# A change to a kernel

A Trainium2 kernel in raw Bass. Each change is traced through the code before it is run; then its result is given, and at the end why.

## The inputs

From the reference program:

~~~python
D_MODEL = 1024
BATCH = 1
SEQ = 512
DEPTH = 2
GRID_W = 64
CTX_LEN = 256
POOL_W = 256
POOL_WINDOWS = (2, 4, 8, 16)
POOL_GROUP = POOL_W // len(POOL_WINDOWS)
CONV_W = 256
CONV_K = 31
DIFF_W = 256
DIFF_HEADS = 4
DIFF_DH = DIFF_W // (2 * DIFF_HEADS)
NA_W = 256
NA_HEADS = 4
NA_DH = NA_W // NA_HEADS
NA_ROWS = 8
NA_COLS = 16
D_MIX = POOL_W + CONV_W + DIFF_W + NA_W
D_FF = 2816
N_MOD = 9
ROPE_BASE = 10000.0
EPS = 1e-6
LN_EPS = 1e-5
Q_BLOCK = 128
NEG_INF = -1e30
OFF_POOL = 0
OFF_CONV = OFF_POOL + POOL_W
OFF_DIFF = OFF_CONV + 2 * CONV_W
OFF_NA = OFF_DIFF + 3 * DIFF_W
D_IN = OFF_NA + 3 * NA_W
kernel_name = "hybrid_parallel_mixer_dit_block"
_drawn_inputs = setup_inputs
def setup_inputs(seed: int = 0) -> dict:
    key = jax.random.key(seed)
    ks = jax.random.split(key, 23)
    nrm = lambda k, shape, s: jax.random.normal(k, shape, jnp.float32) * s
    L, D = DEPTH, D_MODEL
    return {
        'x': nrm(ks[0], (BATCH, SEQ, D), 1.0),
        'c': nrm(ks[1], (BATCH, D), 1.0),
        'ctx': nrm(ks[2], (BATCH, CTX_LEN, D), 1.0),
        'c_ctx': nrm(ks[3], (D,), 1.0),
        'w_mod': nrm(ks[4], (L, D, N_MOD * D), 0.5 * D ** -0.5),
        'b_mod': nrm(ks[5], (L, N_MOD * D), 0.02),
        'g_norm': 1.0 + nrm(ks[6], (L, 3, D), 0.1),
        'ffn_in': nrm(ks[7], (L, 2, D, 2 * D_FF), D ** -0.5),
        'ffn_out': nrm(ks[8], (L, 2, D_FF, D), D_FF ** -0.5),
        'w_in': nrm(ks[9], (L, D, D_IN), D ** -0.5),
        'w_out': nrm(ks[10], (L, D_MIX, D), D_MIX ** -0.5),
        'pool_w': nrm(ks[11], (L, len(POOL_WINDOWS), POOL_GROUP, POOL_GROUP), POOL_GROUP ** -0.5),
        'pool_scale': 1.0 + nrm(ks[12], (L, POOL_W), 0.1),
        'conv_dw': nrm(ks[13], (L, CONV_K, CONV_W), CONV_K ** -0.5),
        'conv_dw_b': nrm(ks[14], (L, CONV_W), 0.02),
        'conv_ln_g': 1.0 + nrm(ks[15], (L, CONV_W), 0.1),
        'conv_ln_b': nrm(ks[16], (L, CONV_W), 0.02),
        'conv_pw': nrm(ks[17], (L, CONV_W, CONV_W), CONV_W ** -0.5),
        'conv_pw_b': nrm(ks[18], (L, CONV_W), 0.02),
        'diff_lambda': nrm(ks[19], (L, 4, DIFF_DH), 0.1),
        'diff_subln_g': 1.0 + nrm(ks[20], (L, 2 * DIFF_DH), 0.1),
        'na_rpb': nrm(ks[21], (L, NA_HEADS, 2 * NA_ROWS - 1, 2 * NA_COLS - 1), 0.1),
        'g_final': 1.0 + nrm(ks[22], (D,), 0.1),
    }
def setup_inputs(seed=0):
    import zlib
    import numpy as np
    out = dict(_drawn_inputs(seed))
    spreads = {}
    factors = {'pool_scale': 2.944,
     'conv_dw_b': 8.0,
     'conv_ln_g': 3.703,
     'conv_ln_b': 23.158,
     'conv_pw_b': 8.0,
     'diff_lambda': 5.851,
     'diff_subln_g': 3.66,
     'na_rpb': 45.157}
    for name, (base, spread) in spreads.items():
        noise = np.random.default_rng([zlib.crc32(name.encode()), seed]).standard_normal(out[name].shape)
        drawn = base * np.exp(spread * noise) if base else spread * noise
        out[name] = jnp.asarray(drawn.astype(out[name].dtype))
    for name, factor in factors.items():
        out[name] = (out[name] * factor).astype(out[name].dtype)
    return out
~~~

## The kernel

This version passes the check below. Parts that the changes do not touch are left out, as marked.

~~~python
import math
import numpy as np
import concourse.bass as bass
from concourse import mybir
F32 = mybir.dt.float32
F32R = mybir.dt.float32r
ALU = mybir.AluOpType
ACT = mybir.ActivationFunctionType
AX_X = mybir.AxisListType.X
P = 128
D = 1024
LAYERS = 2
LAT = 512
CTX = 256
TOK = LAT + CTX
# ... lines 16 to 27 left out
W = 256
WC = W // P
HEADS = 4
DH = 64
DIFF_DH = 32
EPS = 1e-6
# ... lines 34 to 38 left out
POOL_U, CONV_A, CONV_G, DIFF_Q, DIFF_K, DIFF_V, NA_Q, NA_K, NA_V = range(0, 18, 2)
# ... lines 40 to 59 left out
        self.name, self.layer, self.half, self.group = name, layer, half, group
        self.pairs, self.kc, self.tokens, self.first = pairs, kc, tokens, first
        self.next_kc = 0
        self.after_norm = name == "mix_in" or name == "up" and group == 0
def plan_phases():
    out, unit = [], 0
    def add(name, layer, half, group, pairs, kc, tokens):
# ... lines 67 to 72 left out
    for layer in range(LAYERS):
        last = layer == LAYERS - 1
# ... lines 75 to 102 left out
def attention_steps(with_ctx):
    out = []
    for pair in range(HEADS // 2):
        for t, c in [((0, 1), False), ((2, 3), False)] + [((0, 1), True)] * with_ctx:
            out += [("na", 2 * pair + odd, t, c, odd and t[0] == (0 if with_ctx else 2) and c == with_ctx) for odd in range(2)]
    for h in range(HEADS):
        tiles = [(t, False) for t in range(LAT // P)] + [(t, True) for t in range(CTX // P)] * with_ctx
        out += [("diff", h, (t,), c, n == len(tiles) - 1) for n, (t, c) in enumerate(tiles)]
# ... lines 111 to 124 left out
SPLIT_STEPS = (2, 8)
PAIR_PARTS = ((0, 2 * P, False), (2 * P, LAT, False), (LAT, TOK, True))
def value_jobs(with_ctx):
    jobs, at = [], 0
    for pair in range(HEADS // 2):
        for part in range(na_steps(with_ctx)):
# ... lines 131 to 144 left out
def z_segments(layer):
    if layer < LAYERS - 1:
        return [(0, 1, TOK), (1, 2, TOK), (2, 3, TOK), (3, NA_K // 2, TOK), (NA_K // 2, NA_V // 2, TOK), (NA_V // 2, Z_UNITS // 2, TOK)]
    return [(0, 1, LAT), (1, 2, LAT), (2, 3, LAT), (3, DIFF_K // 2, LAT), (DIFF_K // 2, NA_Q // 2, TOK),
            (NA_Q // 2, NA_K // 2, LAT), (NA_K // 2, NA_V // 2, TOK), (NA_V // 2, Z_UNITS // 2, TOK)]
SEMAPHORES = [
    *(f"mod_first{b}" for b in range(MOD_FIRST)), "qk_hi", "qk_lo", "stacked0", "stacked1", "cond", *(f"x_in{m}" for m in range(DC)), "first_in", "first_pad", "first_square", "first_sum", "first_rows", "first_turn", "first_scale", "first_hi", "mod_quads", "mod_turned", "mod_diagonal", "quadsum",
# ... lines 152 to 155 left out
    "early_done", "updated", "normed0", "normed1", "affine", "y_hi", "y_lo", "scale_ready", "gates_ready",
    "rope_tables", "rope_step", "rope_done", "lam_in", "lam_exp", "lam_step", "lam_ready",
    "zeros", "conv_u", "conv_acc", "conv_mean", "conv_cent", "conv_sq", "conv_var", "conv_sqrt",
# ... lines 159 to 165 stand in the diff
    def __init__(self, engine, sems):
        self.engine, self.sems, self.n = engine, sems, {}
    def wait(self, name, more=1):
        self.n[name] = self.n.get(name, 0) + more
        self.engine.wait_ge(self.sems[name], self.n[name])
# ... lines 171 to 175 left out
def trunk(nc, xT, cond, w_mod, b_mod, gains, g_final, w_up, w_down, w_in, w_out, pool_w, conv_pw,
          conv_vec, conv_taps, lam_in, subln, rpb, consts, rope, pool_inv, masks, out):
    sems = {name: nc.alloc_semaphore(name) for name in SEMAPHORES}
    cursor = [((nc.sbuf_base + 31) // 32) * 32]
    def place(name, shape, dtype=F32, at=None):
        size = 4 * int(np.prod(shape[1:]))
        at = (at + 31) // 32 * 32 if at is not None else None
        if at is None:
            at = cursor[0]
            cursor[0] = at + (size + 31) // 32 * 32
        return nc.alloc_sbuf_tensor_at(name, shape, dtype, offset=at)
# ... lines 187 to 210 left out
    eps_t = place("eps_t", [P, 2])
    ones_r = place("ones_r", [P, P], F32R)
    ones = ones_r[:, :].bitcast(F32)
    ident = place("ident", [P, P])
    pairsum = place("pairsum", [P, P])
    at_backward = cursor[0]
    backward = place("backward", [P, P])
    backward_r = place("backward_r", [P, P], F32R, at=at_backward)
    mask = place("mask", [P, 2, GRID_W])
# ... lines 220 to 226 stand in the diff
    rsum = place("rsum", [P, 8])
    nrsum = place("nrsum", [P, 8])
    pick = place("pick", [P, 3, P])
    warm = place("warm", [P, 3])
    at_act = cursor[0]
    act_buf = place("act_buf", [P, TOK])
    hid_buf = place("hid_buf", [P, TOK])
    at_sq = cursor[0]
    sq = [place(f"sq{s}", [P, TOK]) for s in range(2)]
    normed = [sq[0], act_buf, sq[1], hid_buf]
    at_rstd = cursor[0]
# ... lines 238 to 247 left out
    at_h = cursor[0]
    h_hi = place("h_hi", [P, FG, TOK], F32R)
    h_lo = place("h_lo", [P, FG, TOK], F32R)
    assert cursor[0] <= nc.sbuf_usable_end, cursor[0]
# ... lines 252 to 257 left out
    e_more = place("e_more", [P, 4, TOK], at=at_h + 4 * Z_UNITS * TOK)
    v_sb = place("v_sb", [P, TOK // P, 2 * W], at=at_y + 4 * chunk)
    e_sb = place("e_sb", [P, 4, TOK], at=at_y + 8 * chunk)
# ... lines 261 to 266 stand in the diff
    at_free = at_h + 4 * Z_UNITS * TOK
    conv_u = place("conv_u", [P, WC, CONV_LEN], at=at_free)
    pool_a = place("pool_a", [P, POOL_LEN], at=at_free + 4 * WC * CONV_LEN)
# ... lines 270 to 276 left out
    qk_hi = [place(f"qk_hi{i}", [P, TOK], F32R, at=at)
             for i, at in enumerate(at_h + (NA_V + c) * chunk for c in (0, 0, 1, 1))]
    na_hi = [place(f"na_hi{i}", [P, TOK], F32R, at=at_act + i * chunk) for i in range(2)]
    na_lo = [place(f"na_lo{i}", [P, TOK], F32R, at=at_h + (c + 1) * chunk) for i, c in enumerate((NA_Q, NA_K))]
# ... lines 281 to 284 left out
    stacks = [[place(f"stack{h}{i}", [P, TOK], F32R, at=at) for i, at in enumerate(tiles)] for h, tiles in enumerate(places)]
    mixed = [z[:, POOL_U, :], z[:, POOL_U + 1, :], z[:, CONV_A, :], z[:, CONV_G, :],
             z[:, DIFF_V, :], z[:, DIFF_V + 1, :], z[:, NA_Q, :], z[:, NA_Q + 1, :]]
    ps = nc.alloc_psum_tensor("ps", [P, 8 * 512], F32)
    slot = [ps[:, 0:1024], ps[:, 1024:2048]]
    turn = ps[:, 2048:3072]
    outs = ps[:, 3072:4096]
    roots = [turn[:, 0:LAT // 4], turn[:, LAT // 4:LAT // 2]]
    first_roots = [roots[0], outs[:, 1024 - LAT // 8:1024]]
    spread = [turn[:, LAT:2 * LAT], turn[:, LAT // 2:LAT]]
    mod_ps = outs[:, 0:2 * MOD_COLS // QUAD]
    mod_turn = outs[:, 2 * MOD_COLS:4 * MOD_COLS].rearrange("p (t c) -> p t c", t=2)
    first_ps = outs[:, 0:2 * MOD_COLS]
# ... lines 298 to 303 stand in the diff
            return e_sb[:, 2 * (k % 2) + s, :]
        return (e_sb, e_more)[j // 2 % 2][:, 2 * (j % 2) + s, :]
    def spans(tokens):
        return ((0, LAT), (LAT, TOK)) if tokens == TOK else ((0, LAT),)
# ... lines 308 to 339 left out
    def scores_before(layer):
        return sum(2 * len(attention_steps(n < LAYERS - 1)) for n in range(layer))
    def diff_scores(layer):
        return 2 * sum(s[0] == "diff" for s in attention_steps(layer < LAYERS - 1))
# ... lines 344 to 347 left out
    with nc.Block() as block:
        @block.sync
        def _(sp):
# ... lines 351 to 372 left out
                        sp.wait_ge(sems["scores"], scored + na_scores(layer))
                        sp.wait_ge(sems["stacked0"], 16 * 12 * (2 * layer + 1))
                        sp.wait_ge(sems["stacked1"], 16 * 12 * (2 * layer + 1))
                    if h == 3:
                        sp.wait_ge(sems["scores"], scored + na_scores(layer) + 2 * per_head)
# ... lines 378 to 423 left out
        def _(pool):
# ... lines 425 to 447 left out
            def mixer(layer, mods_before):
# ... lines 449 to 461 left out
                def step(instruction):
# ... lines 463 to 496 left out
                def mask_band(h):
                    m = mask[:, 1:2, :].to_broadcast([P, RPB_R - 1, GRID_W])
                    pool.tensor_tensor(bands[h][:, :, :], bands[h][:, :, :], m, ALU.add).then_inc(sems["band_masked"], 1)
                for h in range(HEADS - 1):
                    load_band(h)
                t.wait("band_raw", 16 * 2 * (HEADS - 1))
# ... lines 503 to 512 left out
                for k, (kind, h, tiles, ctx, last) in enumerate(steps):
                    if k == 0:
                        t.wait("band_raw", 16 * 2)
                        mask_band(HEADS - 1)
                    if k in SPLIT_STEPS:
                        part = SPLIT_STEPS.index(k)
                        for n_split in range(2):
                            qk_low(2 * part + n_split, 2 * n_split + part)
                    if k == SPLIT_STEPS[0] + 1:
                        for i, c in enumerate((NA_Q, NA_K)):
                            t.wait("na_hi")
                            w = LAT if c == NA_Q and layer == LAYERS - 1 else TOK
# ... lines 525 to 530 stand in the diff
                    factor = factor.to_broadcast([P, keys.stop - keys.start])
# ... lines 532 to 538 stand in the diff
            pool.wait_ge(sems[f"mod_first{MOD_FIRST - 1}"], 16)
            fetch_mod(MOD_FIRST, wait=False)
            fetched = MOD_FIRST + 1
# ... lines 542 to 555 left out
        def _(act):
# ... lines 557 to 568 left out
            def root(tokens, half, sums=roots):
                a, b, _ = halves(tokens)[half]
                q = (b - a) // 4
                t.wait("norm_sum")
                act.activation(rquads[half][:, 0:q], sums[half][:, 0:q], ACT.Sqrt, bias=eps_t[:, 0:1], scale=1.0 / D).then_inc(sems["norm_sqrt"], 1)
            def make_y(layer, norm, tokens, after=None, after_second=None):
# ... lines 575 to 577 left out
                for m in range(DC):
                    t.wait("normed0")
                    act.activation(y_hi[:, m, a:b], normed[m % 4][:, a:b], ACT.Identity,
                                   bias=mod_vec[:, k, shift + m:shift + m + 1]).then_inc(sems["y_hi"], 1)
# ... lines 582 to 584 left out
                for m in range(DC):
                    t.wait("normed1")
                    act.activation(y_hi[:, m, a:b], normed[m % 4][:, a:b], ACT.Identity,
                                   bias=mod_vec[:, k, shift + m:shift + m + 1]).then_inc(sems["y_hi"], 1)
# ... lines 589 to 717 left out
            def mix_in(p):
# ... lines 719 to 729 left out
                def conv_silu():
                    for c in range(WC):
                        t.wait("conv_norm")
                        act.activation(sq[c][:, 0:n], sq[c][:, 0:n], ACT.Silu, bias=cvecs[:, layer, 2, c:c + 1],
                                       scale=cvecs[:, layer, 1, c:c + 1]).then_inc(sems["conv_act"], 1)
                def body(i, tokens, func, ahead):
                    opening = isinstance(i, int) and i == 0
                    last = isinstance(i, int) and i == p.pairs - 1
# ... lines 738 to 760 left out
            def mixer(layer):
# ... lines 762 to 764 left out
                act.activation(lam[:, 2:4], lam[:, 0:2], ACT.Exp).then_inc(sems["lam_exp"], 1)
                def copy_values(k):
                    act.wait_ge(sems["v_turned"], layer * (TOK // P) + k + 1)
                    act.activation(v_sb[:, k, :], turn[:, 0:512], ACT.Copy).then_inc(sems["v_ready0"], 1)
# ... lines 769 to 771 left out
                def pool_scale():
                    for c in range(WC):
                        t.wait("pool_mm")
                        act.activation(z[:, POOL_U + c, 0:n], (turn, outs)[c][:, 0:n], ACT.Identity,
                                       scale=cvecs[:, layer, 4, c:c + 1]).then_inc(sems["pool_out"], 1)
                def conv_bias(c):
                    t.wait("conv_pw")
                    act.activation(z[:, CONV_A + 2 * c, 0:n], outs[:, 0:n], ACT.Identity,
                                   bias=cvecs[:, layer, 3, c:c + 1]).then_inc(sems["conv_out"], 1)
# ... lines 781 to 788 left out
                for n_job, (kind, h, part, first, n_iter) in enumerate(jobs):
                    c = 6 + h if kind == "na" else 4 + h // 2
# ... lines 791 to 793 left out
                def copy_out(c):
                    act.wait_ge(sems["pv"], jobs_before(layer) + done[c])
                    act.activation(mixed[c][:, 0:n], outs[:, 0:n], ACT.Copy).then_inc(sems["head_out"], 1)
                def exponentials(k, s):
                    kind, h, tiles, ctx, _ = steps[k]
                    keys = slice(LAT, TOK) if ctx else slice(0, TOK)
                    t.wait("neg_max")
                    free = k - 4 if k >= 4 and steps[k - 4][0] == "diff" else k - 2
                    if free >= 0 and (kind == "na" or steps[free][0] == "na" or free == k - 4):
# ... lines 803 to 810 stand in the diff
                    t.wait("turned")
                    if jobs_before(layer) + jobs_by(with_ctx, k):
                        act.wait_ge(sems["pv"], jobs_before(layer) + jobs_by(with_ctx, k))
                    if ctx:
                        act.activation(ctx_probs[hn][:, :, P * q:P * q + P],
                                       turn[:, 0:2 * P].rearrange("p (k q) -> p k q", q=P), ACT.Copy).then_inc(sems["probs_t"], 1)
                    else:
                        act.activation(probs_t[hn][:, :, P * q:P * q + P],
                                       turn[:, 0:TOK].rearrange("p (k q) -> p k q", q=P), ACT.Copy).then_inc(sems["probs_t"], 1)
                for k in range(len(steps) + 4):
                    turned = None if turned_at(steps, k) is None else steps[turned_at(steps, k)]
# ... lines 822 to 844 left out
                    if k == SPLIT_STEPS[0]:
# ... lines 846 to 849 left out
                        for i, c in enumerate((NA_Q, NA_K)):
                            w = n if c == NA_Q else TOK
                            act.activation(na_hi[i][:, 0:w], z[:, c + 1, 0:w], ACT.Copy).then_inc(sems["na_hi"], 1)
                    if k == SPLIT_STEPS[1]:
                        act.wait_ge(sems["stacked0"], 16 * 12 * (2 * layer + 1))
                        act.wait_ge(sems["stacked1"], 16 * 12 * (2 * layer + 1))
                        qk_hi_part(1)
# ... lines 857 to 863 stand in the diff
                        if copy_chunk < 6:
                            t.wait("head_out")
                            act.activation(act_buf[:, 0:n], mixed[copy_chunk][:, 0:n], ACT.Square).then_inc(sems["head_sq"], 1)
                            norm_at = k + 1
                        else:
                            t.skip("head_out")
# ... lines 870 to 872 left out
                act.wait_ge(sems["pv"], jobs_before(layer + 1) - 1)
                for n_made, m in enumerate(MIX_ORDER):
                    if n_made == DC // 2:
                        copy_out(MIX_ORDER[-1])
                        t.wait("head_out")
# ... lines 878 to 884 stand in the diff
                y_made[0] += DC
            for p, (b0, mods) in zip(PHASES, MOD_PLAN):
                if p.name == "up":
                    up(p, mods)
                elif p.name == "down":
# ... lines 890 to 892 left out
                elif p.name == "mix_in":
# ... lines 894 to 899 left out
        def _(dve):
# ... lines 901 to 909 left out
            def mod_block(b):
                dve.wait_ge(sems["mod_raw"], 16 * b - 16 * (MOD_FIRST - 1))
                for k in range(DC):
                    for tok in range(2):
# ... lines 914 to 916 left out
                        if k == 0:
                            ins = dve.tensor_scalar(mod_acc[:, tok, :], mod_raw[:, k, :], c, None, ALU.mult)
                        else:
                            ins = dve.scalar_tensor_tensor(mod_acc[:, tok, :], mod_raw[:, k, :], c, mod_acc[:, tok, :],
                                                           ALU.mult, ALU.add)
                        ins.then_inc(sems["mod_step"], 1)
# ... lines 923 to 925 left out
            def mod_quarters(b):
                dve.wait_ge(sems["mod_turned"], b - (MOD_FIRST - 1))
                dve.tensor_reduce(mod_quads[:, :], mod_turn[:, :, :].rearrange("p t (n q) -> p (t n) q", q=QUAD), AX_X,
                                  ALU.add).then_inc(sems["mod_quads"], 1)
            def mod_finish(b):
                dve.wait_ge(sems["mod_sum"], b - (MOD_FIRST - 1))
                dve.tensor_tensor(mod_diag[:, :, :], mod_ps.rearrange("p (n a) -> p n a", a=P // QUAD),
                                  quad_of[:, :].rearrange("p (n a) -> p n a", n=1).to_broadcast([P, 4, P // QUAD]),
                                  ALU.mult).then_inc(sems["mod_diagonal"], 1)
                dve.wait_ge(sems["mod_diagonal"], 2 * b - (2 * MOD_FIRST - 1))
                dve.tensor_reduce(mod_out[:, :], mod_diag[:, :, :], AX_X, ALU.add).then_inc(sems["mod_diagonal"], 1)
                dve.wait_ge(sems["mod_diagonal"], 2 * b - (2 * MOD_FIRST - 2))
                dve.tensor_tensor(mod_vec[:, :, bass.ds(2 * b, 2)], mod_out[:, :].rearrange("p (t c) -> p t c", t=2),
                                  mod_bias[:, :, bass.ds(2 * b, 2)].to_broadcast([P, 2, 2]),
                                  ALU.add).then_inc(sems["mod_vec"], 1)
# ... lines 941 to 946 left out
            def invert_root(tokens, half):
                a, b, _ = halves(tokens)[half]
# ... lines 949 to 953 left out
            def make_scale(layer, norm):
                mods_ready(layer, 3 * norm + 1)
                a = mod_chunk(layer, 3 * norm + 1)
                for tok in range(2):
                    ins = dve.scalar_tensor_tensor(scale1[:, tok, :], mod_vec[:, tok, a:a + DC], 1.0,
# ... lines 959 to 1022 left out
            def down(p, b0, mods, squares, gate):
# ... lines 1024 to 1031 left out
                def body(i, ahead, with_mod, first):
                    if with_mod:
                        mod_block(b0 + i)
                    for s in range(2):
                        dve.wait_ge(sems["unit_done"], 2 * i + (p.first + s + 1))
                        for k, lo, hi, at in ((0, 0, EVEN, 0), (0, EVEN, LAT, LAT), (1, LAT, TOK, 2 * LAT - EVEN)) if n == TOK else ((0, 0, LAT, 0),):
                            ins = dve.scalar_tensor_tensor(x[:, 2 * i + s, lo:hi], slot[s][:, at:at + hi - lo],
# ... lines 1039 to 1122 left out
            def mix_in(p):
# ... lines 1124 to 1129 left out
                def convolve(n):
                    for _ in range(n):
# ... lines 1132 to 1136 left out
                        if k == 0:
                            ins = dve.tensor_scalar(conv_acc[c][:, 0:conv_out], src, w, cvecs[:, layer, 0, c:c + 1], ALU.mult, ALU.add)
                        else:
                            dve.wait_ge(sems["conv_acc"], layer * WC * CONV_K + taps[0] - 1)
                            ins = dve.scalar_tensor_tensor(conv_acc[c][:, 0:conv_out], src, w, conv_acc[c][:, 0:conv_out], ALU.mult, ALU.add)
                        ins.then_inc(sems["conv_acc"], 1)
                        taps[0] += 1
                def rope(chunk, table):
                    half = DIFF_DH // 4
                    part = z[:, chunk, 0:LAT]
# ... lines 1147 to 1153 left out
                def conv_center():
                    t.wait("conv_mean")
                    for c in range(WC):
                        for (a, b), at in zip(spans(n), (CONV_LAT, CONV_CTX)):
                            ins = dve.scalar_tensor_tensor(sq[c][:, a:b], outs[:, a:b], -1.0 / W, conv_acc[c][:, at], ALU.mult, ALU.add)
# ... lines 1159 to 1168 left out
                for u in range(Z_UNITS):
# ... lines 1170 to 1181 left out
                    if u == CONV_G + 1:
                        copied(CONV_G)
                        copied(CONV_G + 1)
                        for c in range(WC):
                            for kind, (a, b) in kinds(TOK if with_ctx else LAT):
                                at = a + HALO * (kind + 1)
                                dve.tensor_tensor(conv_u[:, c, at:at + b - a], z[:, CONV_A + c, a:b],
                                                  z[:, CONV_G + c, a:b], ALU.mult).then_inc(sems["conv_u"], 1)
# ... lines 1190 to 1192 left out
                    if u == 13:
# ... lines 1194 to 1196 left out
                        for c in range(WC):
                            rope(DIFF_Q + c, 0)
                            if with_ctx:
                                dve.tensor_scalar(z[:, DIFF_Q + c, LAT:TOK], z[:, DIFF_Q + c, LAT:TOK], DIFF_DH ** -0.5, None,
                                                  ALU.mult).then_inc(sems["rope_step"], 1)
# ... lines 1202 to 1205 left out
                    if u == 15:
                        copied(NA_Q)
                        copied(NA_Q + 1)
                        for k in range(2):
                            dve.tensor_tensor(mod_acc[:, 0, DIFF_DH * k:DIFF_DH * k + DIFF_DH], lam_rows[:, layer, 2 * k, :],
                                              lam_rows[:, layer, 2 * k + 1, :], ALU.mult).then_inc(sems["lam_step"], 1)
                        t.wait("lam_step", 2)
                        dve.tensor_reduce(lam[:, 0:2], mod_acc[:, 0, 0:2 * DIFF_DH].rearrange("p (a b) -> p a b", a=2), AX_X,
                                          ALU.add).then_inc(sems["lam_in"], 1)
                        for c in range(WC):
                            nq = TOK if with_ctx else LAT
                            ins = dve.tensor_scalar(z[:, NA_Q + c, 0:nq], z[:, NA_Q + c, 0:nq], DH ** -0.5, None, ALU.mult)
                        ins.then_inc(sems["rope_done"], 1)
                        conv_center()
            def mixer(p):
# ... lines 1221 to 1223 left out
                def lam_rest():
                    t.wait("lam_exp")
                    dve.tensor_tensor(lam[:, 4:5], lam[:, 3:4], lam[:, 2:3], ALU.subtract).then_inc(sems["lam_step"], 1)
                    t.wait("lam_step")
                    dve.tensor_scalar(lam[:, 5:6], lam[:, 4:5], -lam_init(layer), None, ALU.add).then_inc(sems["lam_step"], 1)
                    dve.tensor_scalar(lam[:, 6:7], sub_g[:, layer:layer + 1], 1.0 - lam_init(layer), None, ALU.mult).then_inc(sems["lam_step"], 1)
                    t.wait("lam_step", 2)
                def copy_values(k):
                    dve.wait_ge(sems["v_turned"], layer * (TOK // P) + k + 1)
                    dve.tensor_copy(v_sb[:, k, :], turn[:, 512:1024]).then_inc(sems["v_ready1"], 1)
# ... lines 1234 to 1236 left out
                def maxima(k, s):
                    kind, h, tiles, ctx, _ = steps[k]
                    keys = slice(LAT, TOK) if ctx else slice(0, TOK)
                    e = (k % 4) * 2 + s
                    t.wait("scores")
                    dve.tensor_reduce(nmax[:, e:e + 1], slot[s][:, keys], AX_X, ALU.max,
                                      negate=True).then_inc(sems["neg_max"], 1)
                def invert_sums(k):
                    e0 = (k % 4) * 2
                    t.wait("exp", 2)
# ... lines 1247 to 1257 stand in the diff
                def scale_probs(k):
# ... lines 1259 to 1267 stand in the diff
                    t.wait("head_rstd")
                    dve.scalar_tensor_tensor(mixed[m][:, part], mixed[m][:, part], lam[:, 6:7], hid_buf[:, part],
                                             ALU.mult, ALU.mult).then_inc(sems["head_norm"], 1)
                def copy_second(k):
# ... lines 1272 to 1274 left out
                    kind, h, tiles, ctx, last = steps[m]
                    q = tiles[1]
                    dve.wait_ge(sems["turned"], turned_before(layer) + 2 * (m + 1))
                    if jobs_before(layer) + jobs_by(with_ctx, k):
                        dve.wait_ge(sems["pv"], jobs_before(layer) + jobs_by(with_ctx, k))
                    if ctx:
                        dve.tensor_copy(ctx_probs[h % 2][:, :, P * q:P * q + P],
                                        turn[:, 0:2 * P].rearrange("p (k q) -> p k q", q=P)).then_inc(sems["probs_t"], 1)
                    else:
                        dve.tensor_copy(probs_t[h % 2][:, :, P * q:P * q + P],
                                        turn[:, 0:TOK].rearrange("p (k q) -> p k q", q=P)).then_inc(sems["probs_t"], 1)
                for k in range(len(steps) + 4):
# ... lines 1287 to 1305 left out
                    if norm_at is not None and norm_at <= k < norm_at + n // CTX:
                        if k == norm_at:
                            t.wait("head_sqrt")
                        normalize_head(norm_due, k - norm_at)
                    if 2 <= k < len(steps) + 2:
                        kind, h, tiles, ctx, last = steps[k - 2]
                        if last and kind == "diff" and h == 1:
                            norm_due, norm_at = 4, k + spread + 3
                for m in MIX_ORDER:
                    if m == MIX_ORDER[-1]:
                        t.wait("head_sqrt")
# ... lines 1317 to 1325 left out
            def first_mods(j):
                t.wait("first_turn")
                part = slice(2 * j, 2 * j + 2)
# ... lines 1329 to 1333 left out
                for tok in range(2):
                    ins = dve.scalar_tensor_tensor(scale1[:, tok, part], mod_vec[:, tok, DC + 2 * j:DC + 2 * j + 2], 1.0,
# ... lines 1336 to 1395 left out
        def _(pe):
# ... lines 1397 to 1409 left out
            def norm_reduce(tokens, half):
                a, b, _ = halves(tokens)[half]
# ... lines 1412 to 1418 left out
            def norm_spread(tokens, half):
                a, b, _ = halves(tokens)[half]
# ... lines 1421 to 1426 left out
            def first_mods(j):
# ... lines 1428 to 1437 left out
                mm.then_inc(sems["first_sum"], 1)
# ... lines 1439 to 1482 left out
            def conv_spread(layer):
                t.wait("conv_rstd")
                q = (TOK if layer < LAYERS - 1 else LAT) // 4
                for g in range(4):
                    row, rows = (pick[:, g - 1, :], P) if g else (ones[0:1, :], 1)
                    for a, b in spans(TOK):
                        lo, hi = max(a, q * g), min(b, q * g + q)
# ... lines 1490 to 1495 stand in the diff
                    def unit_ready(s):
                        pe.wait_ge(sems["split_lo"], 2 * i + (p.first + s + 1))
                        if pair0 or not first:
# ... lines 1499 to 1513 left out
                    elif first and p.after_norm:
                        parts = [h for h in halves(p.tokens) if h[1] <= tokens]
                        for half, (a, b, _) in enumerate(parts):
                            for step in range(LAG[half] + p.kc):
# ... lines 1518 to 1521 left out
                                for s, k in ((0, step), (1, step - LAG[half])):
# ... lines 1523 to 1532 left out
                    elif first and p.name == "mix_out":
                        middle = 5 if tokens == TOK else 6
# ... lines 1535 to 1543 stand in the diff
                                unit_ready(s)
                            for n in range(lo, hi):
                                if s == 0:
# ... lines 1547 to 1582 left out
            def mixer(layer):
# ... lines 1584 to 1616 left out
                def scores(k, s):
                    kind, h, tiles, ctx, _ = steps[k]
# ... lines 1619 to 1626 left out
                    else:
                        rows = slice(DH * (h % 2), DH * (h % 2) + DH)
                        q, key, tile = NA_Q + h // 2, NA_K + h // 2, tiles[s]
# ... lines 1630 to 1633 left out
                        pe.wait_ge(sems["na_lo"], 2 * (layer + 1))
# ... lines 1635 to 1645 left out
                    if band:
                        if tile == 0:
                            pe.wait_ge(sems["band_ready"], HEADS * layer + h + 1)
# ... lines 1649 to 1652 left out
                    mm.then_inc(sems["scores"], 1)
# ... lines 1654 to 1666 left out
                def pair_values(pair, part, i, n_iter, piece):
                    a, b, of_ctx = PAIR_PARTS[part]
                    keys = range(LAT // P if of_ctx else 0, TOK // P)
# ... lines 1670 to 1675 left out
                    if i == n_iter - 1 and piece != 0:
                        mm.then_inc(sems["pv"], 1)
                def head_values(h, part, i, n_iter, piece):
                    rows = slice(DH * (h % 2), DH * (h % 2) + DH)
                    products = [(key, False) for key in range(TOK // P)]
                    products += [(key, True) for key in range(LAT // P, TOK // P)] * with_ctx
                    for key, of_ctx in piece_of(products, i, n_iter, piece):
                        if of_ctx:
                            n_key = key - LAT // P
                            mm = pe.matmul(outs[rows, LAT:TOK], v_sb[:, key, DH * h:DH * h + DH], ctx_probs[h % 2][:, n_key, :],
                                           start=(n_key == 0), stop=(key == TOK // P - 1))
                        else:
                            mm = pe.matmul(outs[rows, 0:LAT], v_sb[:, key, DH * h:DH * h + DH], probs_t[h % 2][:, key, :],
                                           start=(key == 0), stop=(key == TOK // P - 1))
                    if i == n_iter - 1 and piece != 0:
                        mm.then_inc(sems["pv"], 1)
# ... lines 1692 to 1698 stand in the diff
                    if tiles_turned:
# ... lines 1700 to 1705 stand in the diff
                    turned = None if turned_at(steps, k) is None else steps[turned_at(steps, k)]
                    for s in range(2):
                        if k < len(steps):
                            scores(k, s)
                        if turned and s < len(turned[2]):
                            if k == 2 and s == 0:
                                t.wait("pool_out")
                            if k == sqrt_at and s == 0:
                                t.wait("head_sqrt")
                            transpose_probs(turned_at(steps, k), s)
                            tiles_turned += 1
                        if s == 0:
                            for kind, h, part, first, n_iter in jobs:
                                if first < k < first + n_iter:
                                    (pair_values if kind == "na" else head_values)(h, part, k - first, n_iter, 0)
# ... lines 1721 to 1723 left out
                        pool_products()
                    if k in (conv_at, conv_at + 1):
                        conv_pointwise(k - conv_at)
# ... lines 1727 to 1735 stand in the diff
                            if k == first:
                                pe.wait_ge(sems["probs_t"], turned_before(layer) + tiles_of(first - (2 if kind == "na" else 3)))
                                if part == 0 and (kind == "na" or h % 2 == 0):
                                    t.wait("head_out" if kind == "diff" or h else "conv_out")
                            (pair_values if kind == "na" else head_values)(h, part, k - first, n_iter, None if k == first else 1)
                            if kind == "diff" and h == 1 and k == first + n_iter - 1:
                                norm_at = k + 1
                t.skip("head_out")
                t.skip("exp", 2)
                pe.wait_ge(sems["exp"], t.n["exp"])
# ... lines 1746 to 1791 left out
def _constants():
    pairsum = np.kron(np.eye(2), np.ones((DH, DH))).astype(np.float32)
# ... lines 1794 to 1803 left out
    scale = np.float32(DIFF_DH ** -0.5)
# ... lines 1805 to 1817 left out
def _layout(x, c, ctx, c_ctx, w_mod, b_mod, g_norm, ffn_in, ffn_out, w_in, w_out, pool_w, pool_scale,
            conv_dw, conv_dw_b, conv_ln_g, conv_ln_b, conv_pw, conv_pw_b, diff_lambda, diff_subln_g,
            na_rpb, g_final):
    tokens = np.concatenate([x[0], ctx[0]], 0)
# ... lines 1822 to 1825 left out
    bias = _feature_major(b_mod.reshape(-1))
# ... lines 1827 to 1858 left out
~~~

## The check

Each version is built for the chip and then run in the instruction-level simulator with its race detector on. The run must end, and the outputs must be finite and agree with the reference within bounds. A version can fail by a data race, a semaphore race, a deadlock, NaN or inf, wrong values, a read of memory that it has not written, or a refusal by the build. The simulator fills memory that was never written with NaN and refuses most reads of bytes that still belong to an earlier tile.

## Change 1, to the kernel above

~~~diff
--- before.py
+++ after.py
@@ -159,7 +159,7 @@
     "conv_rstd", "conv_spread", "conv_norm", "conv_act", "conv_pw", "conv_out",
     "pool_step", "pool_tables", "pool_d", "pool_mm", "pool_out", "mixer_weights", "blocks_zero",
     "v_turned", "v_ready0", "v_ready1", "band_raw", "backward_r", "band_masked", "band_hi", "band_ready",
-    "scores", "neg_max", "exp", "stat", "sums_inverted", "probs", "half_scaled", "first_scaled", "na_hi", "na_lo", "turned", "probs_t", "pv", "head_out",
+    "scores", "neg_max", "exp", "stat", "sums_inverted", "probs", "half_scaled", "combined", "sums_squared", "na_hi", "na_lo", "turned", "probs_t", "pv", "head_out",
     "head_sq", "head_sum", "head_sqrt", "head_rstd", "head_norm", "final", "out_stored",
 ]
 class Tally:
@@ -220,7 +220,9 @@
     cvecs = place("cvecs", [P, LAYERS, 5, WC])
     ctaps = place("ctaps", [P, LAYERS, WC, CONV_K])
     sub_g = place("sub_g", [P, LAYERS])
+    at_lam = cursor[0]
     lam_rows = place("lam_rows", [P, LAYERS, 4, DIFF_DH])
+    first_sum = place("first_sum", [P, HEADS, TOK // P], at=at_lam)
     lam = place("lam", [P, 8])
     nmax = place("nmax", [P, 8])
     esum = place("esum", [P, 8])
@@ -261,6 +263,7 @@
     probs_t = [place(f"probs_t{b}", [P, TOK // P, LAT], at=at) for b, at in enumerate((at_y, at_probs1))]
     o_final = place("o_final", [P, DC, LAT], at=at_y)
     z = place("z", [P, Z_UNITS, TOK], at=at_h)
+    sum_sq = z[:, NA_V, :]
     conv_square = [place(f"conv_square{c}", [P, TOK], at=at_mod + 4 * c * TOK) for c in range(WC)]
     conv_acc = [place(f"conv_acc{c}", [P, CONV_OUT], at=at_h + 4 * (CONV_A + 2 * c) * TOK) for c in range(WC)]
     ctx_probs = [place(f"ctx_probs{b}", [P, CTX // P, CTX], at=at_h + 4 * (CONV_A + 1 + 2 * b) * TOK) for b in range(2)]
@@ -298,6 +301,12 @@
     first_out = [outs[:, 512 + 8 * j:520 + 8 * j].rearrange("p (w c t) -> p w c t", w=2, t=2) for j in range(MOD_FIRST // 2)]
     slot_free = ["slot_free0", "slot_free1"]
     raw_loaded = ["raw_loaded0", "raw_loaded1"]
+    def combined_by_dve(ctx):
+        return slice(LAT, 640) if ctx else slice(0, 512)
+    def first_sum_of(step):
+        kind, h, tiles, ctx, _ = step
+        at = tiles[0] + (LAT // P if ctx else 0)
+        return first_sum[:, h, at:at + 1]
     def probs_of(steps, k, s):
         j = k - sum(step[0] == "na" for step in steps)
         if j < 2:
@@ -525,6 +534,8 @@
                             pool.tensor_tensor(na_lo[i][:, 0:w], z[:, c + 1, 0:w], na_hi[i][:, 0:w].bitcast(F32),
                                                ALU.subtract).then_inc(sems["na_lo"], 1)
                     keys = slice(LAT, TOK) if ctx else slice(0, TOK)
+                    if kind == "diff":
+                        keys = slice(combined_by_dve(ctx).stop, TOK)
                     e = (k % 4) * 2 + 1
                     t.wait("sums_inverted")
                     factor = nrsum[:, e - 1:e] if kind == "diff" else rsum[:, e:e + 1]
@@ -532,7 +543,6 @@
                     probs = probs_of(steps, k, 1)
                     pool.tensor_tensor(probs[:, keys], probs[:, keys], factor, ALU.mult).then_inc(sems["half_scaled"], 1)
                     if kind == "diff":
-                        t.wait("first_scaled")
                         pool.wait_ge(sems["half_scaled"], scores_before(layer) // 2 + k + 1)
                         first = probs_of(steps, k, 0)
                         pool.tensor_tensor(first[:, keys], first[:, keys], probs[:, keys], ALU.add).then_inc(sems["probs"], 1)
@@ -803,8 +813,9 @@
                         before = step_tiles[free - 1] if free else tiles0
                         act.wait_ge(sems["turned"], before + min(s + 1, len(steps[free][2])))
                     e = (k % 4) * 2 + s
+                    total = first_sum_of(steps[k]) if kind == "diff" and s == 0 else esum[:, e:e + 1]
                     act.activation(probs_of(steps, k, s)[:, keys], slot[s][:, keys], ACT.Exp, bias=nmax[:, e:e + 1],
-                                   accum_out=esum[:, e:e + 1]).then_inc(sems["exp"], 1)
+                                   accum_out=total).then_inc(sems["exp"], 1)
                 def copy_probs(k, q):
                     kind, h, tiles, ctx, last = steps[turned_at(steps, k)]
                     hn = h % 2
@@ -857,7 +868,7 @@
                         qk_hi_part(3)
                     if k == norm_at:
                         t.wait("head_sum")
-                        act.activation(hid_buf[:, 0:n], turn[:, 0:n], ACT.Sqrt, bias=eps_t[:, 0:1], scale=1.0 / DH).then_inc(sems["head_sqrt"], 1)
+                        act.activation(hid_buf[:, 0:n], turn[:, 0:n], ACT.Sqrt, scale=1.0 / DH).then_inc(sems["head_sqrt"], 1)
                     copy_chunk = copied_at.get(k)
                     if copy_chunk is not None and copy_chunk != MIX_ORDER[-1]:
                         copy_out(copy_chunk)
@@ -878,7 +889,7 @@
                         act.activation(act_buf[:, 0:n], mixed[MIX_ORDER[-1]][:, 0:n], ACT.Square).then_inc(sems["head_sq"], 1)
                     if n_made == DC - 2:
                         t.wait("head_sum")
-                        act.activation(hid_buf[:, 0:n], turn[:, 0:n], ACT.Sqrt, bias=eps_t[:, 0:1], scale=1.0 / DH).then_inc(sems["head_sqrt"], 1)
+                        act.activation(hid_buf[:, 0:n], turn[:, 0:n], ACT.Sqrt, scale=1.0 / DH).then_inc(sems["head_sqrt"], 1)
                     if n_made == DC - 1:
                         t.wait("head_norm", n // CTX)
                     act.activation(y_hi[:, m, 0:n], mixed[m][:, 0:n], ACT.Copy).then_inc(sems["y_hi"], 1)
@@ -1247,11 +1258,17 @@
                     if k >= 2 or layer:
                         dve.wait_ge(sems["half_scaled"], scores_before(layer) // 2 + k - 1)
                     if steps[k][0] == "diff":
-                        dve.reciprocal(rsum[:, e0:e0 + 2], esum[:, e0:e0 + 2]).then_inc(sems["stat"], 1)
+                        dve.reciprocal(rsum[:, e0 + 1:e0 + 2], esum[:, e0 + 1:e0 + 2]).then_inc(sems["stat"], 1)
                         t.wait("stat")
-                        dve.tensor_scalar(nrsum[:, e0:e0 + 1], rsum[:, e0 + 1:e0 + 2], lam[:, 5:6], None,
-                                          ALU.mult).then_inc(sems["sums_inverted"], 1)
+                        dve.scalar_tensor_tensor(nrsum[:, e0:e0 + 1], rsum[:, e0 + 1:e0 + 2], lam[:, 5:6], first_sum_of(steps[k]),
+                                                 ALU.mult, ALU.mult).then_inc(sems["sums_inverted"], 1)
                         t.skip("sums_inverted")
+                        _, h, _, _, last = steps[k]
+                        if last and h % 2:
+                            for s in range(2):
+                                wide = first_sum[:, h - 1 + s, 0:n // P].rearrange("p (j o) -> p j o", o=1).to_broadcast([P, n // P, DH])
+                                part = sum_sq[:, 0:n].rearrange("p (j s d) -> p j s d", s=2, d=DH)[:, :, s, :]
+                                dve.scalar_tensor_tensor(part, wide, EPS * DH, wide, ALU.mult, ALU.mult).then_inc(sems["sums_squared"], 1)
                     else:
                         dve.reciprocal(rsum[:, e0:e0 + 2], esum[:, e0:e0 + 2]).then_inc(sems["sums_inverted"], 1)
                         t.wait("sums_inverted")
@@ -1259,9 +1276,15 @@
                     kind, h, tiles, ctx, _ = steps[k]
                     keys = slice(LAT, TOK) if ctx else slice(0, TOK)
                     e0 = (k % 4) * 2
-                    first = probs_of(steps, k, 0)[:, keys]
-                    ins = dve.tensor_scalar(first, first, rsum[:, e0:e0 + 1], None, ALU.mult)
-                    ins.then_inc(sems["first_scaled" if kind == "diff" else "probs"], 1)
+                    if kind == "diff":
+                        keys = combined_by_dve(ctx)
+                        first = probs_of(steps, k, 0)[:, keys]
+                        dve.wait_ge(sems["sums_inverted"], scores_before(layer) // 2 + k + 1)
+                        dve.scalar_tensor_tensor(first, probs_of(steps, k, 1)[:, keys], nrsum[:, e0:e0 + 1], first,
+                                                 ALU.mult, ALU.add).then_inc(sems["combined"], 1)
+                    else:
+                        first = probs_of(steps, k, 0)[:, keys]
+                        dve.tensor_scalar(first, first, rsum[:, e0:e0 + 1], None, ALU.mult).then_inc(sems["probs"], 1)
                 def normalize_head(m, i):
                     part = slice(CTX * i, CTX * i + CTX)
                     dve.reciprocal(hid_buf[:, part], hid_buf[:, part]).then_inc(sems["head_rstd"], 1)
@@ -1490,6 +1513,12 @@
                         if lo < hi:
                             mm = pe.matmul(outs[:, lo:hi], row, conv_quad[0:rows, lo - q * g:hi - q * g], start=True, stop=True)
                 mm.then_inc(sems["conv_spread"], 1)
+            def head_sums(n):
+                t.wait("sums_squared", 2)
+                for j in range(n // P):
+                    pe.matmul(turn[:, P * j:P * j + P], pairsum[:, :], act_buf[:, P * j:P * j + P], start=True, stop=False)
+                    mm = pe.matmul(turn[:, P * j:P * j + P], sum_sq[:, P * j:P * j + P], ident[:, :], start=False, stop=True)
+                mm.then_inc(sems["head_sum"], 1)
             def run(p, b0, mods, rhs_hi, rhs_lo, ready, made):
                 pair0 = p.first // 2
                 def body(i, first, with_mod, tokens):
@@ -1535,9 +1564,7 @@
                         t.wait("head_sq")
                         for s, lo, hi in ((0, 0, 2), (None, 0, 0), (0, 2, 4), (1, 0, 4), (0, 4, 7), (1, 4, middle), (0, 7, 8), (1, middle, 8)):
                             if s is None:
-                                for a, b in spans(tokens):
-                                    mm = pe.matmul(turn[:, a:b], pairsum[:, :], act_buf[:, a:b], start=True, stop=True)
-                                mm.then_inc(sems["head_sum"], 1)
+                                head_sums(tokens)
                                 t.skip("head_sqrt")
                                 continue
                             if lo == 0:
@@ -1692,7 +1719,9 @@
                 tiles_turned = turned_before(layer)
                 def transpose_probs(k, s):
                     kind, h, tiles, ctx, _ = steps[k]
-                    if s == 0:
+                    if kind == "diff":
+                        t.wait("combined")
+                    elif s == 0:
                         t.wait("probs")
                     else:
                         pe.wait_ge(sems["half_scaled"], scores_before(layer) // 2 + k + 1)
@@ -1700,6 +1729,8 @@
                         pe.wait_ge(sems["probs_t"], tiles_turned)
                     probs = probs_of(steps, k, s)
                     for n_key, key in enumerate(range(LAT // P if ctx else 0, TOK // P)):
+                        if kind == "diff" and P * key == combined_by_dve(ctx).stop:
+                            t.wait("probs")
                         mm = pe.transpose(turn[:, P * n_key:P * n_key + P], probs[:, P * key:P * key + P], ident[:, :])
                     mm.then_inc(sems["turned"], 1)
                 for k in range(len(steps) + 4):
@@ -1727,9 +1758,7 @@
                     if k == norm_at:
                         t.wait("head_sq")
                         pe.wait_ge(sems["probs_t"], tiles_turned)
-                        for a, b in spans(n):
-                            mm = pe.matmul(turn[:, a:b], pairsum[:, :], act_buf[:, a:b], start=True, stop=True)
-                        mm.then_inc(sems["head_sum"], 1)
+                        head_sums(n)
                         sqrt_at = k + 1
                     for kind, h, part, first, n_iter in jobs:
                         if first <= k < first + n_iter:
~~~

### Trace

1. The diff, hunk by hunk.
- Semaphores: `first_scaled` leaves; `combined` and `sums_squared` arrive.
- `first_sum` [P,4,6] is placed at `at_lam`, over `lam_rows`.
- `sum_sq = z[:, NA_V, :]` names an existing z unit, 768 columns.
- `combined_by_dve` gives keys 0:512 or 512:640; `first_sum_of` indexes head and tile.
- Pool handles only the tail keys of diff steps and drops `t.wait("first_scaled")`.
- ACT's Exp sends its s=0 diff sum to `first_sum`; both head Sqrts lose `bias`.
- DVE inverts only the second sum, folds `first_sum` into `nrsum`, and writes `sum_sq` at the last step of heads 1 and 3. `scale_probs` combines the leading keys.
- PE gains `head_sums` (two call sites) writing `turn`, and `transpose_probs` waits `combined`, then `probs` part way.

2. Does the arithmetic hold? The diff row becomes e0 − λ·(S0/S1)·e1, which is S0 times the old row. The head norm then needs DH·EPS·S0² added to the sum of squares. DVE writes `wide, EPS * DH, wide` with two multiplies: S0²·EPS·DH. Sqrt with scale 1/DH gives S0·sqrt(mean+EPS), and S0 cancels on normalisation. The value matches, provided `eps_t[:, 0:1]` held EPS; the line filling it is left out, though `root` uses the same column with 1/D.

3. Is the transposing matmul right? `pe.matmul(turn block, sum_sq block, ident)` computes `sum_sq.T @ ident`, so out[feature, token] = sum_sq[token, feature]. `sum_sq` has tokens on partitions and (j, s, d) along columns, with feature = 64s+d. `first_sum` column for ctx tile 0 is 0+4 = 4, so 6 columns match n//P = 6, or 4 in layer 1. Each 128-column group starts with `start=True`, then accumulates with `start=False` before the next j begins, so a cleared bank does not spoil an open group. Shapes agree.

4. `first_sum` over `lam_rows`: 4·6·4 = 96 bytes, inside layer 0's 512 bytes. Layer 0's rows are last read by the DVE products at u == 15, waited by `t.wait("lam_step", 2)` before `lam_in` is incremented. ACT's mixer opens with `act.activation(lam[:, 2:4], lam[:, 0:2], ACT.Exp)`, which needs `lam_in`; the wait itself is left out, but that read depends on it. Layer 1 reads from byte 512 on. No collision shows.

5. The DVE/Pool split of a diff step. DVE reads probs1[0:512] and writes probs0[0:512]; Pool writes probs1[512:768] and probs0[512:768]. For ctx, DVE takes 512:640 and Pool 640:768. The ranges are disjoint. DVE's `nrsum` is covered by `dve.wait_ge(sems["sums_inverted"], ... + k + 1)`. Pool's tail waits `half_scaled` before the add. PE waits `combined` before key 0 and `probs` at key 4 (512/128), or key 5 for ctx. `turned` therefore follows every read of both buffers, which guards ACT's reuse four steps later.

6. Counts: each diff step gives one `combined`, one `probs`, one `half_scaled`, one `sums_inverted`. A diff step has one tile, so PE takes one of each of `combined` and `probs`. `sums_squared` gets 2 at head 1 and 2 at head 3; `head_sums` waits 2 at each. These balance. `probs` still mixes DVE (na) and Pool (diff) increments; Pool's diff increment is behind `sums_inverted` of its own step, issued by DVE. Whether the previous na `scale_probs` precedes it lies in the omitted DVE loop.

7. Operands: all are SBUF for DVE and Pool; PE writes `turn` in PSUM. Sqrt without bias has the form already used by the lam Exp. These are legal.

8. Now `sum_sq`'s bytes: unit NA_V = 16 of z, at `at_h + 16*chunk`. Who else lives there? `qk_hi = [... at_h + (NA_V + c) * chunk for c in (0, 0, 1, 1)]`: `qk_hi0` and `qk_hi1` both sit exactly on z unit 16. Is that storage dead when `sum_sq` is first written?

9. The life of `qk_hi1`. ACT calls `qk_hi_part(1)` at k = 8, after waiting for `stacked0` and `stacked1` at 16·12·(2·layer+1), that is, after heads 0 and 1 were stacked out of `qk_hi0`. Pool makes the low part at k = 8 by `qk_low(2, 1)`. The second filling is for heads 2 and 3, whose stacks SP's DMAs build. SP holds head 3 back: `if h == 3: sp.wait_ge(sems["scores"], scored + na_scores(layer) + 2 * per_head)`. So head 3's source bytes in `qk_hi1` must survive until diff scores have run. `per_head`'s definition is left out: it means head 0 done, or heads 0 and 1 done.

10. When does DVE first write `sum_sq`? In `invert_sums(k)` with `last and h % 2`, head 1. In layer 0 the na steps are 0..11, head 0 is 12..17, head 1 is 18..23, so k = 23. It waits `exp` for step 23, an earlier `half_scaled` and `stat`. None reports a DMA's end. If `per_head` counts scores (12), SP's wait passes at score 24+24 = 48, the very score whose Exp releases step 23's sums: DMA and write proceed side by side. If it counts steps (6), the DMAs start about six steps earlier, still with nothing making DVE wait for `stacked1`.

11. Could another chain order it? PE needs head 3's `stacked1` only before head 3's scores, step 30. DVE at k = 23 depends on ACT and PE only through step 23 and its neighbours. `half_scaled` comes from Pool, which has no need of head 3's stack. The printed waits form no path from head 3's DMA completion to the `sum_sq` write. The Trainium skill's DMA page says only the full completion semaphore shows that a DMA has finished; issue order cannot stand in for it.

12. The overlap is real in columns and partitions: `sum_sq[:, 0:n]` covers all 128 partitions, and `qk_hi1` feeds head 3 from some of them. In layer 1 the same holds with 512 columns, first write at step 8+7 = 15. The second write, at head 3's last step, follows head 3's scores and is safe.

13. Ranking: the unordered write of `sum_sq` over `qk_hi1`, while SP's head 3 stacking still reads it, comes first, in layer 0. Corrupted queries would be a later consequence. Remaining places close. The forecast is a data race; the doubt is the omitted SP lines.

Verdict before the run: it fails with a data race (chance of passing: 14 in 100).

### Result

The version failed with a data race.

~~~text
RaceCondition: Single-core race (core 0)
WRITE(z_115) without proper synchronization with prior op READ(qk_hi1_136) that updates stacked1 to 224, but this WRITE only waited on stacked1 >= 192. The prior op is SDMA packets on HWDGE queue of SP (qSPDynamicHW) engines 0,1,2,3,4,5,6,7,8,9,10,11,12,13,14,15 (#145 on engine 0).
Prior Instruction I-377 :  SP DMACopy out=[dt.float32@stack30_155_set+24576:[[768, 32], [1, 768]]] in=[dt.float32@qk_hi1_136_set+49152:[[768, 32], [1, 768]]] queue=qSPDynamicHW mode=Copy oob_is_err=True cce_op=AluOpType.bypass single_packet=False ant_dge_precooked=False  update:S[stacked1]+=16
Current Instruction I-5369 : DVE TensorScalarPtr out=[dt.float32@z_115_set+12288:[[13824, 128], [128, 6], [1, 64]]] in=[dt.float32@first_sum_84_set:[[24, 128], [1, 6], [0, 64]], 0.000064, dt.float32@first_sum_84_set:[[24, 128], [1, 6], [0, 64]]] op0=AluOpType.mult reverse0=False op1=AluOpType.mult reverse1=False apply_transpose=False is_tensor_scalar_addr=False is_scalar_tensor_tensor=True is_tensor_tensor_scan=False negate_second_output=False  update:S[sums_squared]++1
~~~

## Trying a fix

Steps 8 to 12 found this. `z_115` at byte 12288, 768 floats past DIFF_V's row part modulo the view's cut, is the odd-head half of `sum_sq` per the message's DVE write; `qk_hi1_136` feeds `stack30_155`. DVE must hold both `stacked0` and `stacked1` at `16 * 12 * (2 * layer + 2)`.

~~~diff
--- before.py
+++ after.py
@@ -1266,4 +1266,6 @@
                         _, h, _, _, last = steps[k]
                         if last and h % 2:
+                            dve.wait_ge(sems["stacked0"], 16 * 12 * (2 * layer + 2))
+                            dve.wait_ge(sems["stacked1"], 16 * 12 * (2 * layer + 2))
                             for s in range(2):
                                 wide = first_sum[:, h - 1 + s, 0:n // P].rearrange("p (j o) -> p j o", o=1).to_broadcast([P, n // P, DH])
~~~

Both semaphores at their second total of the layer mean that every copy out of `qk_hi1` has landed, so the write comes after the reads. The risk is a deadlock: SP's head 3 copies wait for scores, likely no later than step 23's, which precede this DVE point. The total of twelve copies per head agrees with ACT's wait. A reuse of `sum_sq` before PE's first `head_sums` has read it could be hidden behind this race. Chance of passing: 77 in 100.

The patched version failed with a data race.

~~~text
RaceCondition: Single-core race (core 0)
WRITE(z_115) without proper synchronization with prior op READ(z_115) which is PE instruction #12677, but this WRITE is only synchronized with PE instructions through #12675.
Prior Instruction I-16390 :  PE Matmult out=[dt.float32@ps_set+2048:[[4096, 128], [1, 128]]] in=[dt.float32@ident_75_set:[[128, 128], [1, 128]], dt.float32@z_115_set+12288:[[13824, 128], [1, 128]]] start_tensor_calc=False stop_tensor_calc=True tile_size=(128, 128) tile_position=(0, 0) 
[cut]
~~~

### A second try, on top of the first

The first fault is gone, though the first text's odd-head reading was wrong: 12288 is 16 * 768, the start of unit `NA_V`. A second race now shows. PE #12677 is `head_sums` reading `sum_sq` block 0 into `turn`; #12676 is its `pairsum` product. The message is cut, so the writer is inferred. Synchronisation ends at #12675, likely the last product of `scores(k, 1)`, which stands just before `if k == norm_at`. That fits DVE's write for heads 2 and 3, released by the last step's Exp while PE still owes chunk 4's `head_sums`, likely in layer 1 with its fewer steps. One `sum_sq` serves both pairs and, for the write reported here, nothing holds its second filling. DVE must wait for the layer's first `head_sum`, counted `2 * layer + 1`, which marks the end of those reads.

~~~diff
--- before.py
+++ after.py
@@ -1268,4 +1268,6 @@
                             dve.wait_ge(sems["stacked0"], 16 * 12 * (2 * layer + 2))
                             dve.wait_ge(sems["stacked1"], 16 * 12 * (2 * layer + 2))
+                            if h == HEADS - 1:
+                                dve.wait_ge(sems["head_sum"], 2 * layer + 1)
                             for s in range(2):
                                 wide = first_sum[:, h - 1 + s, 0:n // P].rearrange("p (j o) -> p j o", o=1).to_broadcast([P, n // P, DH])
~~~

`head_sum` rises on the last matmul of `head_sums`, twice a layer, so the second filling follows every read of the first. The next increment itself needs `sums_squared` from this filling, so the count is stable. The risk is a cycle: PE's `head_sums` needs ACT's square, copied tiles and the first filling, likely all made from steps before the last. A left-out order of ACT or DVE could still break that, or another race could follow. Chance of passing: 80 in 100.

The patched version passed the check.

The run confirms the two fillings' waits together; it was not on a chip. The patch cures both races and keeps change 1 whole, but DVE may now stand at head 3's last step until PE's first `head_sums`. No run tested the `stacked0` wait alone. The writer, layer 1 and `scores(k, 1)` in the second try are guesses, made from a cut message and left-out lines, which the pass fits without proving. The first try is also wrong to call 12288 a byte: the message counts floats, and the write it shows is the even-head half of the first filling.

## Why change 1 failed

For the copies, the rule is the Trainium skill's DMA page: only the full completion count shows that a DMA has finished. On a chip the first write could overwrite head 3's rows of `qk_hi1` before they are copied.

The second race has a plain reuse rule: a buffer may be refilled only by a write that is ordered after every reader of the first filling, and an Exp after PE's scores does not report products that PE issues later.

Before change 1 no `sum_sq` write existed, and the matmuls that made the head sums read only `pairsum` and `act_buf`.

The trace in hindsight. The forecast of the first fault was right. Steps 8 to 11 decided it: the shared unit 16, head 3's late copies and the lack of a path from `stacked1` to DVE. Steps 9 and 10 rested on the unprinted `per_head`, and the two cases offered were a guess.

Two statements are false. Step 12 says that the second write "follows head 3's scores and is safe"; those scores do not cover PE's read of the first filling in `head_sums`, and the run that followed the first patch showed an unordered write over that read. Step 13 says "Remaining places close", but step 6 had left open whether the previous na `scale_probs` precedes Pool's `probs` increment, and step 2 had left the filling of `eps_t` open.

The patched version's pass leaves both open places without a reported fault; it settles nothing about the chip.

To carry over. When new scratch reuses a tile that DMAs copy from, list every later DMA that reads those bytes and check that the writer is ordered, by its own wait or through other waits, after the full count of all of them, not only of an earlier filling on the same semaphore. When the scratch is itself filled twice, check also that the second filling is ordered after every reader of the first.
